# A change to a kernel

A Trainium2 kernel in raw Bass for eight cores. Each change is traced through the code before it is run; then its result is given, and at the end why.

## The inputs

From the reference program:

~~~python
D_MODEL = 1024
BATCH = 4
SEQ = 4096
DEPTH = 1
GLA_HEADS = 4
GLA_DK = D_MODEL // 2
GLA_DV = D_MODEL
GLA_HEAD_K = GLA_DK // GLA_HEADS
GLA_HEAD_V = GLA_DV // GLA_HEADS
GATE_RANK = 16
GATE_TAU = 16.0
CHUNK = 64
CONV_WIDTH = D_MODEL
CONV_K = 3
D_FF = 4 * D_MODEL
EPS = 1e-6
N_MOD = 6
SPLITS = [GLA_DK, GLA_DK, GLA_DV, GLA_DV, GATE_RANK,
          CONV_WIDTH, CONV_WIDTH, CONV_WIDTH, D_MODEL, D_MODEL]
IN_WIDTH = sum(SPLITS)
SPLIT_IDX = [int(s) for s in np.cumsum(SPLITS)[:-1]]
kernel_name = "hybrid_gla_shortconv_adaln_block"
def setup_inputs(seed: int = 0) -> dict:
    key = jax.random.key(seed)
    ks = jax.random.split(key, 20)
    L, D = DEPTH, D_MODEL
    nrm = lambda k, shape, s: jax.random.normal(k, shape, jnp.float32) * s
    return {
        "x": jax.random.normal(ks[0], (BATCH, SEQ, D), jnp.float32),
        "c": jax.random.normal(ks[1], (BATCH, D), jnp.float32),
        "w_ada": nrm(ks[2], (L, D, N_MOD * D), 0.2 * D ** -0.5),
        "b_ada": nrm(ks[3], (L, N_MOD * D), 0.02),
        "norm1_w": 1.0 + nrm(ks[4], (L, D), 0.02),
        "w_in": nrm(ks[5], (L, D, IN_WIDTH), D ** -0.5),
        "w_gate_up": nrm(ks[6], (L, GATE_RANK, GLA_DK), GATE_RANK ** -0.5),
        "b_gate": nrm(ks[7], (L, GLA_DK), 0.02),
        "gla_norm_w": 1.0 + nrm(ks[8], (L, GLA_HEAD_V), 0.02),
        "conv_w": nrm(ks[9], (L, CONV_K, CONV_WIDTH), CONV_K ** -0.5),
        "w_proj_a": nrm(ks[10], (L, GLA_DV, D), GLA_DV ** -0.5),
        "w_proj_b": nrm(ks[11], (L, CONV_WIDTH, D), CONV_WIDTH ** -0.5),
        "w_out": nrm(ks[12], (L, D, D), D ** -0.5),
        "norm2_w": 1.0 + nrm(ks[13], (L, D), 0.02),
        "w_mlp1": nrm(ks[14], (L, D, D_FF), D ** -0.5),
        "w_mlp2": nrm(ks[15], (L, D_FF, D), D_FF ** -0.5),
        "final_norm_w": 1.0 + nrm(ks[16], (D,), 0.02),
    }
~~~

## The kernel

This version passes the check below. Parts that the changes do not touch are left out, as marked.

~~~python
import numpy as np
from contextlib import ExitStack
import concourse.bass as bass
import concourse.mybir as mybir
from concourse.bass_utils import run_bass_kernel_spmd
F32 = mybir.dt.float32
BF16 = mybir.dt.bfloat16
AF = mybir.ActivationFunctionType
ALU = mybir.AluOpType
D = 1024
TOK = 2048
NW = 5
NTMP = 6
EPS = 1e-6
Q0, K0, V0, G0, LR0, CB0, CC0, CX0, GA0, GB0 = 0, 512, 1024, 2048, 3072, 3088, 4112, 5136, 6160, 7184
C_CT, C_BADA, C_N1, C_N2, C_CW, C_GNW, C_FLAG, C_BG, NCONST = 0, 8, 40, 48, 56, 80, 82, 84, 88
BLK = 256
class Ev:
    __slots__ = ("eng", "sem", "val", "know", "dma")
    def __init__(self, eng, sem, val, know, dma):
        self.eng, self.sem, self.val, self.know, self.dma = eng, sem, val, know, dma
class Prog:
    ENGS = ("pe", "act", "dve", "pool", "sp")
    def __init__(self):
# ... lines 25 to 29 left out
        self.readers = {}
    def op(self, eng, fn, reads=(), writes=(), dma=None):
        deps = []
        is_dma = dma is not None
        for k in reads:
            ev = self.last_w.get(k)
            if ev is not None:
                deps.append(ev)
        for k in writes:
            ev = self.last_w.get(k)
            if ev is not None and (is_dma or ev.dma or ev.eng != eng or eng != "pe"):
                deps.append(ev)
            for ev in self.readers.get(k, ()):
                if is_dma or ev.dma or ev.eng != eng or eng != "pe":
                    deps.append(ev)
        kn = self.know[eng]
        waits = {}
        for ev in sorted(dict.fromkeys(deps), key=lambda ev: -ev.val):
            if kn.get(ev.sem, 0) >= ev.val:
                continue
            waits[ev.sem] = max(waits.get(ev.sem, 0), ev.val)
            for s_, v_ in ev.know.items():
                if kn.get(s_, 0) < v_:
                    kn[s_] = v_
        if fn is None:
            self.streams[eng].append((list(waits.items()), None, None, 0))
            return
        if is_dma:
            sem = dma
            self.dcnt[sem] = self.dcnt.get(sem, 0) + 16
            val = self.dcnt[sem]
            amt = 16
        else:
            sem = "E_" + eng
            self.cnt[eng] += 1
            val = self.cnt[eng]
            amt = 1
        evk = dict(kn)
        evk[sem] = val
        ev = Ev(eng, sem, val, evk, is_dma)
        for k in reads:
            self.readers.setdefault(k, []).append(ev)
        for k in writes:
            self.last_w[k] = ev
            self.readers[k] = []
        self.streams[eng].append((list(waits.items()), fn, sem, amt))
    def sems(self):
        s = {"E_" + e for e in self.ENGS}
        s |= set(self.dcnt.keys())
        return sorted(s)
class Buf:
    def __init__(self, nc, base, name, shape, dt, off):
        self.t = nc.alloc_sbuf_tensor_at(name, [128] + list(shape), dt, offset=base + off)
        self.es = 4 if dt == F32 else 2
        self.off = off
        self.n = int(np.prod(shape))
    def k(self, *spans):
        out = []
        for a, n in (spans or ((0, self.n),)):
            lo, hi = self.off + a * self.es, self.off + (a + n) * self.es
            out += [("S", i) for i in range(lo // BLK, (hi + BLK - 1) // BLK)]
        return out
def plan():
    p = [("ada", i) for i in range(4)] + [("k", 0), ("q", 0), ("v", 0), ("v", 1)]
    for m in range(8):
        p += [("c", m), ("ada", 4 + m)]
    p += [("g", 0), ("g", 1)] + [("m", m) for m in range(8)] + [("o", 0), ("o", 1)]
    for qd in range(4):
        p += [("w1", 2 * qd), ("w1", 2 * qd + 1), ("w2", 2 * qd), ("w2", 2 * qd + 1)]
    return p
def weave(*lists):
    tot = [max(sum(c for c, _ in l), 1e-9) for l in lists]
    pos = [0] * len(lists)
# ... lines 103 to 109 left out
def build_nc():
    nc = bass.Bass("TRN2", target_bir_lowering=False)
    def din(name, shape):
        return nc.dram_tensor(name, shape, F32, kind="ExternalInput").ap()
    x_cur = din("x_cur", [16, 128, D])
    x_prev = din("x_prev", [16, 128, D])
    W = {
# ... lines 117 to 127 left out
    out_d = nc.dram_tensor("out", [TOK, D], F32, kind="ExternalOutput").ap()
    with ExitStack() as es:
        def sb(name, shape, dt):
            return es.enter_context(nc.sbuf_tensor(name, shape, dt))
# ... lines 132 to 144 left out
        modT = sb("modT", [128, 32], F32)
        a1T = sb("a1T", [128, 8], F32)
        a2T = sb("a2T", [128, 8], F32)
        ss = sb("ss", [128, 4], F32)
        lnv = sb("lnv", [128, 4], F32)
        rstd = sb("rstd", [128, 4], F32)
# ... lines 151 to 161 left out
        KB = 1024
# ... lines 163 to 165 left out
        def B(name, shape, dt, off):
            return Buf(nc, base, name, shape, dt, off)
        hT = B("hT", [4, 8, 512], BF16, oA)
        Mb = B("Mb", [4, 1024], BF16, oA + 16 * KB)
        MT = B("MT", [8, 512], BF16, oA + 24 * KB)
        h32T = B("h32T", [8, 128], F32, oA + 8 * KB)
        w32q = B("w32q", [8, 512], F32, oB)
        w32k = B("w32k", [8, 512], F32, oB + 16 * KB)
        ogT = B("ogT", [4, 8, 512], BF16, oB)
        xb = B("xb", [4, 1024], F32, oC)
# ... lines 176 to 182 left out
        xn32 = B("xn32", [1024], F32, oD)
# ... lines 184 to 195 left out
        on = [B(f"on{i}", [4, 256], BF16, oF + 10 * KB + i * 2 * KB) for i in range(2)]
# ... lines 197 to 201 left out
        psf = [es.enter_context(nc.psum_tensor(f"psf{i}", [128, 512], F32)) for i in range(8)]
        psb = [p_[:, :].bitcast(BF16) for p_ in psf]
        P = Prog()
        def A(out, in_, func, r, w, **kw):
            P.op("act", lambda e: e.activation(out=out, in_=in_, func=func, **kw), r, w)
        def Vtt(out, a, b, op, r, w):
            P.op("dve", lambda e: e.tensor_tensor(out=out, in0=a, in1=b, op=op), r, w)
        def Vts(out, a, s1, s2, op0, op1, r, w):
            P.op("dve", lambda e: e.tensor_scalar(out=out, in0=a, scalar1=s1, scalar2=s2, op0=op0, op1=op1), r, w)
        def Vsmul(out, a, s, r, w):
            P.op("dve", lambda e: e.tensor_scalar_mul(out=out, in0=a, scalar1=s), r, w)
        def Vsadd(out, a, s, r, w):
            P.op("dve", lambda e: e.tensor_scalar_add(out=out, in0=a, scalar1=s), r, w)
        def Vstt(out, a, s, b, op0, op1, r, w, **kw):
            P.op("dve", lambda e: e.scalar_tensor_tensor(out=out, in0=a, scalar=s, in1=b, op0=op0, op1=op1, **kw), r, w)
        def Vcopy(out, a, r, w):
            P.op("dve", lambda e: e.tensor_copy(out=out, in_=a), r, w)
        def Vscan(out, d0, d1, r, w):
            P.op("dve", lambda e: e.tensor_tensor_scan(out=out, data0=d0, data1=d1, initial=0.0, op0=ALU.mult, op1=ALU.add), r, w)
        def MM(mms, r, w):
            def fn(e):
                ins = None
                for (o, l, rh, st, sp_) in mms:
                    ins = e.matmul(out=o, lhsT=l, rhs=rh, start=st, stop=sp_)
                return ins
            P.op("pe", fn, r, w)
        def TR(trs, r, w, idn=None):
            idn = ident if idn is None else idn
            def fn(e):
                ins = None
                for (o, i) in trs:
                    ins = e.transpose(out=o, in_=i, identity=idn[:, :])
                return ins
            P.op("pe", fn, list(r) + ["ident"], w)
        rr = {}
        def bank(pool=(0, 1, 2, 3, 4, 5, 6, 7)):
            i = rr.get(pool, 0)
            rr[pool] = i + 1
            b = pool[i % len(pool)]
            return psf[b], [("ps", b)], psb[b]
        ti = [0]
        def tmp():
            i = ti[0] % NTMP
            ti[0] += 1
            return tmps[i].t, tmps[i].k()
        plan_ = plan()
        wi = [0]
        wd = [0]
        def rec_load(j):
            name, i = plan_[j]
            n = 3072 if name == "c" else 4096
            src, dst = W[name][i], wsl[j % NW][:, 0:n]
            P.op("pool", lambda e: e.dma_start(out=dst, in_=src), [], [("w", j % NW)], dma=f"w{j % NW}")
        def use(name, i):
            j = wi[0]
            wi[0] += 1
            assert plan_[j] == (name, i), (plan_[j], name, i)
            n = 3072 if name == "c" else 4096
            kc = {"c": 24, "m": 32}.get(name, 8)
            return wsl[j % NW][:, 0:n].rearrange("p (k c) -> p k c", k=kc), ("w", j % NW)
        def done_w(n=1):
            for _ in range(n):
                j = wd[0] + NW
                wd[0] += 1
                if j < len(plan_):
                    rec_load(j)
        def hk(t, kc=None):
            return hT.k((t * 4096, 4096)) if kc is None else hT.k((t * 4096 + kc * 512, 512))
        flag_ap = cst[:, C_FLAG:C_FLAG + 1]
        cT = cst[:, C_CT:C_CT + 8]
        def xload(i, dst=xb, sub=4):
            src = x_prev if i < 4 else x_cur
            for s in range(4):
                c = (i % 4) * 4 + s
                d = s if dst is xb else c
                P.op("sp", lambda e, c=c, d=d: e.dma_start(out=dst.t[:, d, :], in_=src[c]), [],
                     dst.k((d * 1024, 1024)), dma=f"x{d}")
        P.op("sp", lambda e: e.dma_start(out=cst[:, :], in_=consts_d), [], ["cst"], dma="c0")
        xload(0)
        P.op("sp", lambda e: e.dma_start(out=wg[0:16, :], in_=wga_d), [], ["wg"], dma="c1")
        for j in range(4):
            rec_load(j)
        P.op("pool", lambda e: e.dma_start(out=wlr[:, :, :].rearrange("p k c -> p (k c)"), in_=wlr_d), [], ["wlr"], dma="c7")
        rec_load(4)
        P.op("pool", lambda e: e.memset(identf[:, :], 0.0), [], ["identf"])
        P.op("pool", lambda e: e.affine_select(out=identf[:, :], in_=identf[:, :], pattern=[[-1, 128]],
                                               compare_op=ALU.not_equal, fill=1.0, base=0, channel_multiplier=1),
             ["identf"], ["identf"])
        P.op("pool", lambda e: e.memset(cmask[:, :], 1.0), [], ["cmask"])
        P.op("pool", lambda e: e.affine_select(out=cmask[:, :], in_=cmask[:, :], pattern=[[1, 128]],
                                               compare_op=ALU.is_ge, fill=0.0, base=0, channel_multiplier=-1),
# ... lines 293 to 297 left out
        for s in range(4):
            P.op("pool", lambda e, s=s: e.memset(smask[:, s * 128:s * 128 + 1], 0.0), ["smask"], ["smask"])
        A(ce[:, :], cT, AF.Exp, ["cst"], ["ce"], scale=-1.0)
        Vcopy(ident[:, :], identf[:, :], ["identf"], ["ident"])
        Vsadd(ce[:, :], ce[:, :], 1.0, ["ce"], ["ce"])
        P.op("dve", lambda e: e.reciprocal(out=ce[:, :], in_=ce[:, :]), ["ce"], ["ce"])
        Vtt(cact[:, :], ce[:, :], cT, ALU.mult, ["ce", "cst"], ["cact"])
        Vcopy(cact_bf[:, :], cact[:, :], ["cact"], ["cactbf"])
        Vsmul(nbg[:, :], cst[:, C_BG:C_BG + 4], -1.0, ["cst"], ["nbg"])
        def ada(ci):
            wt, wk = use("ada", ci)
            fm = {0: 0, 1: 0, 2: 1, 3: 1, 6: 2, 7: 2, 8: 3, 9: 3}
            p_, pk, _ = bank()
            if ci in fm:
                j0 = fm[ci] * 8 + (ci % 2) * 4
                MM([(p_[:, jj:jj + 1], wt[:, kc, jj * 128:(jj + 1) * 128], cact_bf[:, kc:kc + 1], kc == 0, kc == 7)
                    for jj in range(4) for kc in range(8)], [wk, "cactbf"], pk)
                Vtt(modT[:, j0:j0 + 4], p_[:, 0:4], cst[:, C_BADA + j0:C_BADA + j0 + 4], ALU.add,
                    pk + ["cst"], [("modT", j0)])
            else:
                b_ = gb[0] if ci in (4, 5) else gb[1]
                o = (ci % 2) * 512
                MM([(p_[:, :], cbm.t[:, kc, :], wt[:, kc, :], kc == 0, kc == 7) for kc in range(8)], [wk] + cbm.k(), pk)
                Vtt(b_.t[:, o:o + 512], p_[:, :], b_.t[:, o:o + 512], ALU.add, pk + b_.k((o, 512)), b_.k((o, 512)))
            done_w()
        def mod_finish(which):
            sc0, nw0, dst, key = (8, C_N1, a1T, "a1T") if which == 1 else (24, C_N2, a2T, "a2T")
            Vsadd(dst[:, :], modT[:, sc0:sc0 + 8], 1.0, [("modT", sc0), ("modT", sc0 + 4)], [key])
            Vtt(dst[:, :], dst[:, :], cst[:, nw0:nw0 + 8], ALU.mult, [key, "cst"], [key])
        ALLB = (0, 1, 2, 3, 4, 5, 6, 7)
        DB = (5, 6, 7)
        def xn_of(i):
            return xns[i % 2] if i < 5 else xns[1]
        def slot_of(i):
            return 2 + i % 2 if i < 4 else i - 4
        def norm(i):
            xn = xn_of(i)
            for s in range(4):
                A(xn.t[:, s, :], xb.t[:, s, :], AF.Square, xb.k((s * 1024, 1024)), xn.k((s * 1024, 1024)) + [("ss", s)],
                  accum_out=ss[:, s:s + 1])
                A(lnv[:, s:s + 1], ss[:, s:s + 1], AF.Ln, [("ss", s)], [("lnv", s)], scale=1.0 / D, bias=EPS)
                A(rstd[:, s:s + 1], lnv[:, s:s + 1], AF.Exp, [("lnv", s)], [("rstd", s)], scale=-0.5)
                Vsmul(xn.t[:, s, :], xb.t[:, s, :], rstd[:, s:s + 1], xb.k((s * 1024, 1024)) + [("rstd", s)],
                      xn.k((s * 1024, 1024)))
                if i == 4 and s == 0:
                    Vsmul(xn32.t[:, :], xb.t[:, 0, :], rstd[:, 0:1], xb.k((0, 1024)) + [("rstd", 0)], xn32.k())
            if i < 7:
                xload(i + 1)
        def tr_piece(i, kc, pool):
            xn, sl = xn_of(i), slot_of(i)
            def f():
                _, pk, pb = bank(pool)
                TR([(pb[:, s * 128:(s + 1) * 128], xn.t[:, s, kc * 128:(kc + 1) * 128]) for s in range(4)], xn.k(), pk)
                rd = pk + ["a1T", ("modT", 0), ("modT", 4)]
                if kc % 2:
                    Vts(hT.t[:, sl, kc, :], pb[:, 0:512], a1T[:, kc:kc + 1], modT[:, kc:kc + 1], ALU.mult, ALU.add,
                        rd, hk(sl, kc))
                else:
                    A(hT.t[:, sl, kc, :], pb[:, 0:512], AF.Identity, rd, hk(sl, kc), scale=a1T[:, kc:kc + 1],
                      bias=modT[:, kc:kc + 1])
            return (0.25, f)
        def lr_piece(i, pool):
            sl = slot_of(i)
            def f():
                p_, pk, _ = bank(pool)
                MM([(p_[0:16, :], wlr[:, kc, :], hT.t[:, sl, kc, :], kc == 0, kc == 7) for kc in range(8)],
                   ["wlr"] + hk(sl), pk)
                lr_, lk = tmp()
                A(lr_[0:16, :], p_[0:16, :], AF.Copy, pk, lk)
                lrp[0] = (lr_, lk)
            return (1.73, f)
        e2p = {}
        lrp = {}
        def gate_pieces(i, pool):
            prev = i < 4
            def f(h):
                p_, pk, _ = bank(pool)
                lr_, lk = lrp[0]
                MM([(p_[:, :], wg[0:16, h * 128:(h + 1) * 128], lr_[0:16, :], True, True)], ["wg"] + lk, pk)
                z, zk = tmp()
                A(z[:, :], p_[:, :], AF.Exp, pk + ["nbg"], zk, scale=-1.0, bias=nbg[:, h:h + 1])
                A(z[:, :], z[:, :], AF.Ln, zk, zk, bias=1.0)
                bk = Bt.k((h * 512, 512))
                if prev:
                    Vscan(Bt.t[:, h, :], done1[:, 0:1].to_broadcast([128, 512]), z[:, :], zk + ["done1"], bk)
                    Vts(nb[:, h:h + 1], Bt.t[:, h, 511:512], -1.0 / 16.0, None, ALU.mult, ALU.bypass, bk, [("nb", h)])
                else:
                    Vscan(Bt.t[:, h, :], smask[:, :], z[:, :], zk + ["smask"], bk)
            def g(h):
                e2, e2k = tmp()
                A(e2[:, :], Bt.t[:, h, :], AF.Exp, Bt.k((h * 512, 512)) + [("nb", h)], e2k, scale=1.0 / 16.0,
                  bias=nb[:, h:h + 1])
                e2p[h] = (e2, e2k)
            def last():
                if prev:
                    g(2)
                    g(3)
                    A(dP[:, :], nb[:, :], AF.Exp, [("nb", h) for h in range(4)], ["dP"])
                else:
                    A(dec[i % 2][:, :].rearrange("p (h s) -> p h s", h=4),
                      Bt.t[:, :, :].rearrange("p h (s c) -> p h s c", s=4)[:, :, :, 127:128].rearrange("p h s c -> p h (s c)"),
                      AF.Exp, Bt.k(), [("dec", i % 2)], scale=-1.0 / 16.0)
            def piece(h):
                def run():
                    f(h)
                    if prev and h >= 2:
                        g(h - 2)
                    if h == 3:
                        last()
                return run
            return [(1.2, piece(h)) for h in range(4)]
        wk_, wkk = None, None
        def kprev(i, h):
            sl = slot_of(i)
            def f():
                p_, pk, _ = bank(ALLB)
                MM([(p_[:, :], wk_[:, kc, h * 128:(h + 1) * 128], hT.t[:, sl, kc, :], kc == 0, kc == 7) for kc in range(8)],
                   [wkk] + hk(sl), pk)
                e2, e2k = e2p[h]
                Vstt(kdT[0].t[:, h, :], p_[:, :], 1.0, e2[:, :], ALU.mult, ALU.mult, pk + e2k,
                     kdT[0].k((h * 512, 512)) + [("ksp", h)], accum_out=ksp[:, h:h + 1])
            return (1.73, f)
        def ktr(par, h, pool, eng="dve"):
            def f():
                _, pk, pb = bank(pool)
                TR([(pb[:, s * 128:(s + 1) * 128], kdT[par].t[:, h, s * 128:(s + 1) * 128]) for s in range(4)],
                   kdT[par].k((h * 512, 512)), pk)
                if eng == "dve":
                    Vcopy(ke[par].t[:, h, :], pb[:, 0:512], pk, ke[par].k((h * 512, 512)))
                else:
                    A(ke[par].t[:, h, :], pb[:, 0:512], AF.Copy, pk, ke[par].k((h * 512, 512)))
            return (0.25, f)
        def m_piece(i, h, n):
            xn = xn_of(i)
            def f():
                p_, pk, _ = bank(ALLB)
                MM([(p_[:, :], ke[0].t[:, h, s * 128:(s + 1) * 128], xn.t[:, s, n * 512:(n + 1) * 512], s == 0, s == 3)
                    for s in range(4)], ke[0].k((h * 512, 512)) + xn.k(), pk)
                mk = Mf.k((h * 1024 + n * 512, 512))
                Vstt(Mf.t[:, h, n * 512:(n + 1) * 512], Mf.t[:, h, n * 512:(n + 1) * 512], dP[:, h:h + 1], p_[:, :],
                     ALU.mult, ALU.add, mk + pk + ["dP"], mk)
                if h == 0 and n == 0:
                    Vtt(ks[:, :], ks[:, :], dP[:, :], ALU.mult, ["ks", "dP"], ["ks"])
                    Vtt(ks[:, :], ks[:, :], ksp[:, :], ALU.add, ["ks"] + [("ksp", h_) for h_ in range(4)], ["ks"])
            return (0.86, f)
        def run(ps):
            for _, f in ps:
                f()
        norm(0)
        for ci in range(4):
            ada(ci)
        mod_finish(1)
        Vcopy(sh_bf[:, :], modT[:, 0:8], [("modT", 0), ("modT", 4)], ["shbf"])
        run([tr_piece(0, kc, ALLB) for kc in range(8)])
        norm(1)
        run([lr_piece(0, ALLB)])
        run(gate_pieces(0, ALLB))
        wk_, wkk = use("k", 0)
        for i in range(4):
            if i == 2:
                P.op("sp", lambda e: e.dma_start(out=w32q.t[:, :, :].rearrange("p k c -> p (k c)"), in_=W["q"][0]), [], w32q.k(), dma="c5")
                P.op("sp", lambda e: e.dma_start(out=w32k.t[:, :, :].rearrange("p k c -> p (k c)"), in_=W["k"][0]), [], w32k.k(), dma="c6")
            run([kprev(i, h) for h in range(4)])
            run([tr_piece(i + 1, kc, ALLB) for kc in range(8)])
            if i == 3:
                Vcopy(hTh[:, :, :], hT.t[:, slot_of(3), :, 510:512], hk(slot_of(3)), ["hTh"])
            run([ktr(0, h, ALLB, "act" if h % 2 else "dve") for h in range(4)])
            ms = [m_piece(i, h, n) for h in range(4) for n in range(2)]
            run(ms[0:4])
            run([lr_piece(i + 1, ALLB)])
            run(ms[4:6])
            run(gate_pieces(i + 1, ALLB))
            run(ms[6:8])
            norm(i + 2)
        wq, wqk = use("q", 0)
        wv = [use("v", n) for n in range(2)]
        def special_front():
            for half in range(2):
                p_, pk, _ = bank(DB)
                TR([(p_[:, j * 128:(j + 1) * 128], xn32.t[:, (half * 4 + j) * 128:(half * 4 + j + 1) * 128]) for j in range(4)],
                   xn32.k() + ["identf"], pk, idn=identf)
                for j in range(4):
                    kc = half * 4 + j
                    Vts(h32T.t[:, kc, :], p_[:, j * 128:(j + 1) * 128], a1T[:, kc:kc + 1], modT[:, kc:kc + 1],
                        ALU.mult, ALU.add, pk + ["a1T", ("modT", 0), ("modT", 4)], h32T.k((kc * 128, 128)))
        def q_piece(t, h):
            par = t % 2
            def f():
                E1, E1k = tmp()
                A(E1[:, :], Bt.t[:, h, :], AF.Exp, Bt.k((h * 512, 512)), E1k, scale=-1.0 / 16.0)
                p_, pk, _ = bank(DB)
                hs = slice(h * 128, (h + 1) * 128)
                MM([(p_[:, :], wq[:, kc, hs], hT.t[:, t, kc, :], kc == 0, kc == 7) for kc in range(8)], [wqk] + hk(t), pk)
                if t == 0:
                    MM([(p_[:, 0:128], w32q.t[:, kc, hs], h32T.t[:, kc, :], kc == 0, kc == 7) for kc in range(8)],
                       w32q.k() + h32T.k(), pk)
                Vstt(qdT[par].t[:, h, :], p_[:, :], 128.0 ** -0.5, E1[:, :], ALU.mult, ALU.mult, pk + E1k,
                     qdT[par].k((h * 512, 512)))
                if t == 0:
                    Vstt(qd32.t[:, h, :], p_[:, 0:128], 128.0 ** -0.5, E1[:, 0:128], ALU.mult, ALU.mult, pk + E1k,
                         qd32.k((h * 128, 128)))
            return (1.73, f)
        def k_piece(t, h):
            par = t % 2
            def f():
                e2, e2k = tmp()
                A(e2[:, :], Bt.t[:, h, :], AF.Exp, Bt.k((h * 512, 512)), e2k, scale=1.0 / 16.0)
                p_, pk, _ = bank(DB)
                hs = slice(h * 128, (h + 1) * 128)
                MM([(p_[:, :], wk_[:, kc, hs], hT.t[:, t, kc, :], kc == 0, kc == 7) for kc in range(8)], [wkk] + hk(t), pk)
                if t == 0:
                    MM([(p_[:, 0:128], w32k.t[:, kc, hs], h32T.t[:, kc, :], kc == 0, kc == 7) for kc in range(8)],
                       w32k.k() + h32T.k(), pk)
                Vtt(kdT[par].t[:, h, :], p_[:, :], e2[:, :], ALU.mult, pk + e2k, kdT[par].k((h * 512, 512)))
                if t == 0:
                    Vtt(kd32.t[:, h, :], p_[:, 0:128], e2[:, 0:128], ALU.mult, pk + e2k, kd32.k((h * 128, 128)))
            return (1.73, f)
        def v_piece(t, n, s):
            vb = v_sb[t % 2]
            def f():
                p_, pk, _ = bank(DB)
                wv_, wvk = wv[n]
                MM([(p_[:, :], hT.t[:, t, kc, s * 128:(s + 1) * 128], wv_[:, kc, :], kc == 0, kc == 7) for kc in range(8)],
                   [wvk] + hk(t), pk)
                o = vb.t[:, s, n * 512:(n + 1) * 512]
                vk = vb.k((s * 1024 + n * 512, 512))
                if s % 2 == 0:
                    Vcopy(o, p_[:, :], pk, vk)
                else:
                    A(o, p_[:, :], AF.Copy, pk, vk)
            return (1.73, f)
        def m_cast():
            for h in range(4):
                if h % 2:
                    Vcopy(Mb.t[:, h, :], Mf.t[:, h, :], Mf.k((h * 1024, 1024)), Mb.k((h * 1024, 1024)))
                else:
                    A(Mb.t[:, h, :], Mf.t[:, h, :], AF.Copy, Mf.k((h * 1024, 1024)), Mb.k((h * 1024, 1024)))
        def s0_pieces():
            def shw(n):
                def f():
                    p_, pk, _ = bank(DB)
                    MM([(p_[0:1, :], sh_bf[:, kc:kc + 1], wv[n][0][:, kc, :], kc == 0, kc == 7) for kc in range(8)],
                       ["shbf", wv[n][1]], pk)
                    A(shv.t[0:1, n, :], p_[0:1, :], AF.Copy, pk, shv.k((n * 512, 512)))
                return (1.73, f)
            def ksrow():
                p_, pk, _ = bank(DB)
                MM([(p_[0:1, h * 128:(h + 1) * 128], ks[:, h:h + 1], identf[:, :], True, True) for h in range(4)],
                   ["ks", "identf"], pk)
                A(ksr.t[0:1, :], p_[0:1, :], AF.Copy, pk, ksr.k())
            def tr(kc):
                def f():
                    _, pk, pb = bank(DB)
                    TR([(pb[:, h * 128:(h + 1) * 128], Mb.t[:, h, kc * 128:(kc + 1) * 128]) for h in range(4)], Mb.k(), pk)
                    rd = pk + ["a1T"]
                    if kc % 2:
                        Vsmul(MT.t[:, kc, :], pb[:, 0:512], a1T[:, kc:kc + 1], rd, MT.k((kc * 512, 512)))
                    else:
                        A(MT.t[:, kc, :], pb[:, 0:512], AF.Copy, rd, MT.k((kc * 512, 512)), scale=a1T[:, kc:kc + 1])
                return (0.25, f)
            def st(hp):
                def f():
                    p_, pk, _ = bank(DB)
                    mms = []
                    for j in range(2):
                        h = hp * 2 + j
                        o = p_[:, j * 256:(j + 1) * 256]
                        mms += [(o, MT.t[:, kc, h * 128:(h + 1) * 128], wv[h // 2][0][:, kc, (h % 2) * 256:(h % 2) * 256 + 256],
                                 kc == 0, False) for kc in range(8)]
                        mms.append((o, ksr.t[0:1, h * 128:(h + 1) * 128],
                                    shv.t[0:1, h // 2, (h % 2) * 256:(h % 2) * 256 + 256], False, True))
                    MM(mms, MT.k() + [wv[hp][1]] + ksr.k() + shv.k(), pk)
                    sk = S32.k((hp * 512, 512))
                    Vsmul(S32.t[:, hp * 2:hp * 2 + 2, :].rearrange("p h c -> p (h c)"), p_[:, :], flag_ap, pk + ["cst"], sk)
                    A(S_bf[0].t[:, hp * 2:hp * 2 + 2, :], S32.t[:, hp * 2:hp * 2 + 2, :], AF.Copy, sk,
                      S_bf[0].k((hp * 512, 512)))
                return (2.0, f)
            return ([shw(0), shw(1), (0.3, ksrow)] + [tr(kc) for kc in range(8)] + [st(0), st(1)])
        def gla_pieces(t):
# ... lines 577 to 579 left out
            def phaseA(s):
                cs = slice(s * 128, (s + 1) * 128)
                g = t * 4 + s
                def f():
                    p_, pk, _ = bank((0,))
                    if g == 0:
                        MM([(p_[:, h * 128:(h + 1) * 128], kd32.t[:, h, :], qd32.t[:, h, :], True, True) for h in range(4)],
                           kd32.k() + qd32.k(), pk)
                    else:
                        MM([(p_[:, h * 128:(h + 1) * 128], kdT[par].t[:, h, cs], qdT[par].t[:, h, cs], True, True)
                            for h in range(4)], kdT[par].k() + qdT[par].k(), pk)
                    sc = scb[g % 2]
                    Vtt(sc.t[:, :].rearrange("p (h c) -> p h c", h=4), p_[:, :].rearrange("p (h c) -> p h c", h=4),
                        cmask[:, :].unsqueeze(1).to_broadcast([128, 4, 128]), ALU.mult, pk + ["cmask"], sc.k())
                return (0.25, f)
            def phaseU(s):
                cs = slice(s * 128, (s + 1) * 128)
                g = t * 4 + s
                def f():
                    pts = []
                    for hp in range(2):
                        pt, ptk, _ = bank((1, 2))
                        MM([(pt[:, j * 256:(j + 1) * 256], ke[par].t[:, hp * 2 + j, cs],
                             v_.t[:, s, (hp * 2 + j) * 256:(hp * 2 + j + 1) * 256], True, True) for j in range(2)],
                           ke[par].k((hp * 1024, 1024)) + v_.k((s * 1024, 1024)), ptk)
                        pts.append((pt, ptk))
                    for h in range(4):
                        pt, ptk = pts[h // 2]
                        dk, d_ap = (["done1"], done1[:, h:h + 1]) if g == 0 else (
                            [("dec", (g - 1) // 4 % 2)], dec[(g - 1) // 4 % 2][:, h * 4 + (g - 1) % 4:h * 4 + (g - 1) % 4 + 1])
                        sk = S32.k((h * 256, 256))
                        Vstt(S32.t[:, h, :], S32.t[:, h, :], d_ap, pt[:, (h % 2) * 256:(h % 2 + 1) * 256], ALU.mult, ALU.add,
                             sk + ptk + dk, sk)
                    if g < 15:
                        for h in range(4):
                            A(S_bf[(g + 1) % 2].t[:, h, :], S32.t[:, h, :], AF.Copy, S32.k((h * 256, 256)) + [("dec", par)],
                              S_bf[(g + 1) % 2].k((h * 256, 256)), scale=dec[par][:, h * 4 + s:h * 4 + s + 1])
                return (0.45, f)
            def phaseO(s):
                cs = slice(s * 128, (s + 1) * 128)
                g = t * 4 + s
                def f():
                    sc, Sb, o_ = scb[g % 2], S_bf[g % 2], on[g % 2]
                    pos = []
                    for hp in range(2):
                        po, pok, _ = bank((3, 4))
                        mms = []
                        for j in range(2):
                            h = hp * 2 + j
                            mms.append((po[:, j * 256:(j + 1) * 256], sc.t[:, h * 128:(h + 1) * 128],
                                        v_.t[:, s, h * 256:(h + 1) * 256], True, False))
                            mms.append((po[:, j * 256:(j + 1) * 256], qdT[par].t[:, h, cs], Sb.t[:, h, :], False, True))
                        MM(mms, sc.k() + v_.k((s * 1024, 1024)) + qdT[par].k() + Sb.k((hp * 512, 512)), pok)
                        pos.append((po, pok))
                    i0 = s * 4
                    for h in range(4):
                        po, pok = pos[h // 2]
                        A(o_.t[:, h, :], po[:, (h % 2) * 256:(h % 2 + 1) * 256], AF.Square, pok,
                          o_.k((h * 256, 256)) + [("sso", i0 + h)], accum_out=sso[:, i0 + h:i0 + h + 1])
                    A(lno[:, i0:i0 + 4], sso[:, i0:i0 + 4], AF.Ln, [("sso", i0 + h) for h in range(4)], [("lno", s)],
                      scale=1.0 / 256, bias=EPS)
                    A(rso[:, i0:i0 + 4], lno[:, i0:i0 + 4], AF.Exp, [("lno", s)], [("rso", s)], scale=-0.5)
                    for h in range(4):
                        po, pok = pos[h // 2]
                        Vsmul(o_.t[:, h, :], po[:, (h % 2) * 256:(h % 2 + 1) * 256], rso[:, i0 + h:i0 + h + 1],
                              pok + [("rso", s)], o_.k((h * 256, 256)))
                return (0.9, f)
            def phaseT(s):
                g = t * 4 + s
                def f():
                    o_ = on[g % 2]
                    _, pk, pb = bank((0,))
                    TR([(pb[:, kc * 128:(kc + 1) * 128], o_.t[:, kc // 2, (kc % 2) * 128:(kc % 2) * 128 + 128]) for kc in range(8)],
                       o_.k(), pk)
                    Vcopy(ogT.t[:, t, :, s * 128:(s + 1) * 128], pb[:, :].rearrange("p (k c) -> p k c", k=8), pk,
                          [x for kc in range(8) for x in ogT.k((t * 4096 + kc * 512 + s * 128, 128))])
                return (0.45, f)
            out = [phaseA(0), phaseU(0)]
            for s in range(4):
                if s + 1 < 4:
                    out.append(phaseA(s + 1))
                out.append(phaseO(s))
                if s + 1 < 4:
                    out.append(phaseU(s + 1))
                if s >= 1:
                    out.append(phaseT(s - 1))
            return out + [phaseT(3)]
        def dense(t):
            qk = []
            for h in range(4):
                qk += [q_piece(t, h), k_piece(t, h)]
                if h >= 1:
                    qk.append(ktr(t % 2, h - 1, DB))
            vs = [v_piece(t, n, s) for n in range(2) for s in range(4)]
            out = qk + [vs[0], ktr(t % 2, 3, DB), vs[1]]
            if t < 3:
                i = t + 5
                out += [tr_piece(i, 0, DB), tr_piece(i, 1, DB), vs[2], tr_piece(i, 2, DB), tr_piece(i, 3, DB), vs[3],
                        tr_piece(i, 4, DB), tr_piece(i, 5, DB), vs[4], tr_piece(i, 6, DB), tr_piece(i, 7, DB), vs[5],
                        vs[6], lr_piece(i, DB), vs[7]]
                if i < 7:
                    out.append((0.01, lambda: norm(i + 1)))
                out += gate_pieces(i, DB)
            else:
                out += vs[2:]
            return out
        m_cast()
        special_front()
        d0 = dense(0)
        weave(d0[0:11], [])
        weave(d0[11:], s0_pieces())
        for t in range(1, 4):
            weave(gla_pieces(t - 1), dense(t))
        done_w(4)
        def cw_ap(m, j):
            c = C_CW + m * 3 + j
            return cst[:, c:c + 1]
        ubi = [0]
        cw = {}
        def conv_piece(m, t, pool):
            def f():
                if t == 0:
                    cw[m] = use("c", m)
                wc, wck = cw[m]
                if t == 0:
                    ph, phk, _ = bank(pool)
                    MM([(ph[:, 0:2], wc[:, kc, :], hTh[:, kc, :], kc == 0, kc == 7) for kc in range(8)]
                       + [(ph[:, 2:4], wc[:, 8 + kc, :], hTh[:, kc, :], kc == 0, kc == 7) for kc in range(8)],
                       [wck, "hTh"], phk)
                    th, thk = tmp()
                    A(th[:, 0:2], ph[:, 0:2], AF.Copy, phk, thk)
                    Vtt(th[:, 2:4], th[:, 0:2], ph[:, 2:4], ALU.mult, thk + phk, thk)
                    u0 = ub[ubi[0] % 3]
                    Vsmul(u0.t[:, 0:2], th[:, 2:4], flag_ap, thk + ["cst"], u0.k())
                pc, pck, _ = bank(pool)
                MM([(pc[:, :], wc[:, kc, :], hT.t[:, t, kc, :], kc == 0, kc == 7) for kc in range(8)], [wck] + hk(t), pck)
                px, pxk, _ = bank(pool)
                MM([(px[:, :], wc[:, 8 + kc, :], hT.t[:, t, kc, :], kc == 0, kc == 7) for kc in range(8)], [wck] + hk(t), pxk)
                pb_, pbk, _ = bank(pool)
                MM([(pb_[:, :], wc[:, 16 + kc, :], hT.t[:, t, kc, :], kc == 0, kc == 7) for kc in range(8)], [wck] + hk(t), pbk)
                c_, ck = tmp()
                A(c_[:, :], pc[:, :], AF.Copy, pck, ck)
                u = ub[ubi[0] % 3]
                ubi[0] += 1
                Vtt(u.t[:, 2:514], c_[:, :], px[:, :], ALU.mult, ck + pxk, u.k())
                if t < 3:
                    un = ub[ubi[0] % 3]
                    A(un.t[:, 0:2], u.t[:, 512:514], AF.Copy, u.k(), un.k())
                a_, ak = tmp()
                A(a_[:, :], u.t[:, 2:514], AF.Copy, u.k() + ["cst"], ak, scale=cw_ap(m, 2))
                Vstt(a_[:, :], u.t[:, 1:513], cw_ap(m, 1), a_[:, :], ALU.mult, ALU.add, u.k() + ["cst"] + ak, ak)
                Vstt(a_[:, :], u.t[:, 0:512], cw_ap(m, 0), a_[:, :], ALU.mult, ALU.add, u.k() + ["cst"] + ak, ak)
                Vtt(cbuT.t[:, t, m, :], a_[:, :], pb_[:, :], ALU.mult, ak + pbk, cbuT.k((t * 4096 + m * 512, 512)))
                if t == 3:
                    done_w()
            return (5.2, f)
        def ada_piece(ci):
            def f():
                if ci == 4:
                    for kc in range(8):
                        Vsmul(cbm.t[:, kc, :], cact[:, kc:kc + 1].to_broadcast([128, 128]), 1.0, ["cact"], cbm.k((kc * 128, 128)))
                    for b in range(2):
                        P.op("sp", lambda e, b=b: e.dma_start(out=gb[b].t[:, :], in_=bgb_d[:, b * D:(b + 1) * D]), [],
                             gb[b].k(), dma=f"c{2 + b}")
                ada(ci)
                if ci == 9:
                    mod_finish(2)
            return (1.9, f)
        cps = []
        for m in range(8):
            pool = DB if m < 2 else ALLB
            cps += [conv_piece(m, t, pool) for t in range(4)] + [ada_piece(4 + m)]
        weave(gla_pieces(3), cps[0:8])
        run(cps[8:])
        wgs = [use("g", n) for n in range(2)]
        for m in range(8):
            wg_, wgk = wgs[m // 4]
            for t in range(4):
                p_, pk, _ = bank()
                MM([(p_[:, :], wg_[:, kc, (m % 4) * 128:(m % 4) * 128 + 128], hT.t[:, t, kc, :], kc == 0, kc == 7) for kc in range(8)],
                   [wgk] + hk(t), pk)
                g_, gk = tmp()
                A(g_[:, :], p_[:, :], AF.Silu, pk, gk)
                ok = ogT.k((t * 4096 + m * 512, 512))
                Vstt(ogT.t[:, t, m, :], ogT.t[:, t, m, :], cst[:, C_GNW + m % 2:C_GNW + m % 2 + 1], g_[:, :],
                     ALU.mult, ALU.mult, ok + gk + ["cst"], ok)
            if m % 4 == 3:
                done_w()
        for m in range(8):
            wm, wmk = use("m", m)
            for t in range(4):
# ... lines 771 to 773 left out
                pga, pgak, _ = bank()
                MM([(pga[:, :], wm[:, 8 + kc, :], hT.t[:, t, kc, :], kc == 0, kc == 7) for kc in range(8)], [wmk] + hk(t), pgak)
                ra, rak = tmp()
                A(ra[:, :], pga[:, :], AF.Sigmoid, pgak, rak)
                Vtt(ra[:, :], ra[:, :], pya[:, :], ALU.mult, rak + pyak, rak)
                pyb, pybk, _ = bank()
                MM([(pyb[:, :], wm[:, 16 + kc, :], cbuT.t[:, t, kc, :], kc == 0, kc == 7) for kc in range(8)],
                   [wmk] + cbuT.k((t * 4096, 4096)), pybk)
                pgb, pgbk, _ = bank()
                MM([(pgb[:, :], wm[:, 24 + kc, :], hT.t[:, t, kc, :], kc == 0, kc == 7) for kc in range(8)], [wmk] + hk(t), pgbk)
                rb, rbk = tmp()
                A(rb[:, :], pgb[:, :], AF.Sigmoid, pgbk, rbk)
                Vtt(rb[:, :], rb[:, :], pyb[:, :], ALU.mult, rbk + pybk, rbk)
                Vtt(zT.t[:, t, m, :], ra[:, :], rb[:, :], ALU.add, rak + rbk, zT.k((t * 4096 + m * 512, 512)))
            done_w()
        for i in range(4, 8):
            xload(i, dst=x1)
        wo = [use("o", n) for n in range(2)]
        def x1k(s, n=None):
            return x1.k((s * 1024, 1024)) if n is None else x1.k((s * 1024 + n * 512, 512))
        def add_x1(s, n, p_, pk, g_):
            t_, tk = tmp()
            Vtt(t_[:, :], p_[:, :], g_.t[:, n * 512:(n + 1) * 512], ALU.mult, pk + g_.k((n * 512, 512)), tk)
            Vtt(x1.t[:, s, n * 512:(n + 1) * 512], x1.t[:, s, n * 512:(n + 1) * 512], t_[:, :], ALU.add, x1k(s, n) + tk, x1k(s, n))
        def sumsq(s, jout, jk):
            j = s % 4
            A(jout, x1.t[:, s, :], AF.Square, x1k(s), jk + [("ss", j)], accum_out=ss[:, j:j + 1])
            A(lnv[:, j:j + 1], ss[:, j:j + 1], AF.Ln, [("ss", j)], [("lnv", j)], scale=1.0 / D, bias=EPS)
            A(rstd[:, j:j + 1], lnv[:, j:j + 1], AF.Exp, [("lnv", j)], [("rstd", j)], scale=-0.5)
# ... lines 803 to 884 left out
        S = {n: es.enter_context(nc.semaphore(n)) for n in sem_names}
        block = es.enter_context(nc.Block())
        def run_stream(eng_name):
            def body(e):
                for (waits, fn, sem, amt) in P.streams[eng_name]:
                    for (s_, v_) in waits:
                        e.wait_ge(S[s_], v_)
                    if fn is not None:
                        fn(e).then_inc(S[sem], amt)
            return body
# ... lines 895 to 900 left out
_NC = None
def kernel(x, c, w_ada, b_ada, norm1_w, w_in, w_gate_up, b_gate, gla_norm_w, conv_w,
# ... lines 903 to 909 left out
    pa, pb = f(w_proj_a)[0], f(w_proj_b)[0]
    def cols(w, c0, n):
        return w[:, c0:c0 + n].reshape(8, 128, n).transpose(1, 0, 2)
    def chunks(w, c0, m):
        return np.ascontiguousarray(np.stack([cols(w, c0 + i * 512, 512).reshape(128, 4096) for i in range(m)]))
# ... lines 915 to 941 left out
    if _NC is None:
        _NC = build_nc()
# ... lines 944 to 961 left out
~~~

## The check

Each version is built for the chip and then run in the instruction-level simulator with its race detector on. The run must end, and the outputs must be finite and agree with the reference within bounds. A version can fail by a data race, a semaphore race, a deadlock, NaN or inf, wrong values, a read of memory that it has not written, or a refusal by the build. The simulator fills memory that was never written with NaN and refuses most reads of bytes that still belong to an earlier tile. The race detector takes semaphore waits and drains, with what follows from them, as order. Queue order serves between TensorE's matmuls and transposes, except in the row-tile case below; on another engine it does not order a compute instruction's write after an earlier compute instruction's read, whatever the distance. It also counts as data races, when nothing orders them, two engines on one PSUM bank and 32-partition quadrant, reads included; two matmuls from different row tiles of one tiling mode into one bank and quadrant; and two Pool instructions in which different Q7 cores both read or both write the same 16 partitions, the cores being counted from each operand's start partition. A wait on an engine's compute instruction covers its earlier compute instructions. Most reads of SBUF or PSUM bytes last written under another tensor's name are refused, padding included.

## Change 1, to the kernel above

~~~diff
--- before.py
+++ after.py
@@ -247,11 +247,11 @@
         plan_ = plan()
         wi = [0]
         wd = [0]
-        def rec_load(j):
+        def rec_load(j, after=()):
             name, i = plan_[j]
             n = 3072 if name == "c" else 4096
             src, dst = W[name][i], wsl[j % NW][:, 0:n]
-            P.op("pool", lambda e: e.dma_start(out=dst, in_=src), [], [("w", j % NW)], dma=f"w{j % NW}")
+            P.op("pool", lambda e: e.dma_start(out=dst, in_=src), list(after), [("w", j % NW)], dma=f"w{j % NW}")
         def use(name, i):
             j = wi[0]
             wi[0] += 1
@@ -259,22 +259,22 @@
             n = 3072 if name == "c" else 4096
             kc = {"c": 24, "m": 32}.get(name, 8)
             return wsl[j % NW][:, 0:n].rearrange("p (k c) -> p k c", k=kc), ("w", j % NW)
-        def done_w(n=1):
+        def done_w(n=1, after=()):
             for _ in range(n):
                 j = wd[0] + NW
                 wd[0] += 1
                 if j < len(plan_):
-                    rec_load(j)
+                    rec_load(j, after)
         def hk(t, kc=None):
             return hT.k((t * 4096, 4096)) if kc is None else hT.k((t * 4096 + kc * 512, 512))
         flag_ap = cst[:, C_FLAG:C_FLAG + 1]
         cT = cst[:, C_CT:C_CT + 8]
-        def xload(i, dst=xb, sub=4):
+        def xload(i, dst=xb, after=()):
             src = x_prev if i < 4 else x_cur
             for s in range(4):
                 c = (i % 4) * 4 + s
                 d = s if dst is xb else c
-                P.op("sp", lambda e, c=c, d=d: e.dma_start(out=dst.t[:, d, :], in_=src[c]), [],
+                P.op("sp", lambda e, c=c, d=d: e.dma_start(out=dst.t[:, d, :], in_=src[c]), list(after),
                      dst.k((d * 1024, 1024)), dma=f"x{d}")
         P.op("sp", lambda e: e.dma_start(out=cst[:, :], in_=consts_d), [], ["cst"], dma="c0")
         xload(0)
@@ -319,7 +319,6 @@
                 o = (ci % 2) * 512
                 MM([(p_[:, :], cbm.t[:, kc, :], wt[:, kc, :], kc == 0, kc == 7) for kc in range(8)], [wk] + cbm.k(), pk)
                 Vtt(b_.t[:, o:o + 512], p_[:, :], b_.t[:, o:o + 512], ALU.add, pk + b_.k((o, 512)), b_.k((o, 512)))
-            done_w()
         def mod_finish(which):
             sc0, nw0, dst, key = (8, C_N1, a1T, "a1T") if which == 1 else (24, C_N2, a2T, "a2T")
             Vsadd(dst[:, :], modT[:, sc0:sc0 + 8], 1.0, [("modT", sc0), ("modT", sc0 + 4)], [key])
@@ -330,19 +329,27 @@
             return xns[i % 2] if i < 5 else xns[1]
         def slot_of(i):
             return 2 + i % 2 if i < 4 else i - 4
-        def norm(i):
+        def sq(i, s):
+            if i < 6:
+                j_, jk = hT.t[:, 1, 0:2, :].rearrange("p k c -> p (k c)"), hT.k((4096, 1024))
+            else:
+                j_, jk = tmp()
+                j_ = j_[:, :].bitcast(BF16)
+            A(j_, xb.t[:, s, :], AF.Square, xb.k((s * 1024, 1024)), jk + [("ss", s)],
+              accum_out=ss[:, s:s + 1])
+            if s == 3:
+                A(lnv[:, :], ss[:, :], AF.Ln, [("ss", s_) for s_ in range(4)], ["lnv"], scale=1.0 / D, bias=EPS)
+                A(rstd[:, :], lnv[:, :], AF.Exp, ["lnv"], ["rstd"], scale=-0.5)
+        def xscale(i, s):
             xn = xn_of(i)
-            for s in range(4):
-                A(xn.t[:, s, :], xb.t[:, s, :], AF.Square, xb.k((s * 1024, 1024)), xn.k((s * 1024, 1024)) + [("ss", s)],
-                  accum_out=ss[:, s:s + 1])
-                A(lnv[:, s:s + 1], ss[:, s:s + 1], AF.Ln, [("ss", s)], [("lnv", s)], scale=1.0 / D, bias=EPS)
-                A(rstd[:, s:s + 1], lnv[:, s:s + 1], AF.Exp, [("lnv", s)], [("rstd", s)], scale=-0.5)
-                Vsmul(xn.t[:, s, :], xb.t[:, s, :], rstd[:, s:s + 1], xb.k((s * 1024, 1024)) + [("rstd", s)],
-                      xn.k((s * 1024, 1024)))
-                if i == 4 and s == 0:
-                    Vsmul(xn32.t[:, :], xb.t[:, 0, :], rstd[:, 0:1], xb.k((0, 1024)) + [("rstd", 0)], xn32.k())
-            if i < 7:
-                xload(i + 1)
+            Vsmul(xn.t[:, s, :], xb.t[:, s, :], rstd[:, s:s + 1], xb.k((s * 1024, 1024)) + ["rstd"],
+                  xn.k((s * 1024, 1024)))
+            if i == 4 and s == 0:
+                Vsmul(xn32.t[:, :], xb.t[:, 0, :], rstd[:, 0:1], xb.k((0, 1024)) + ["rstd"], xn32.k())
+        def sq_piece(i, s):
+            return (0.01, lambda: sq(i, s))
+        def xs_piece(i, s):
+            return (0.01, lambda: xscale(i, s))
         def tr_piece(i, kc, pool):
             xn, sl = xn_of(i), slot_of(i)
             def f():
@@ -443,32 +450,56 @@
         def run(ps):
             for _, f in ps:
                 f()
-        norm(0)
+        for s in range(4):
+            sq(0, s)
+        for s in range(4):
+            xscale(0, s)
+        hold = []
+        for kp in range(4):
+            _, pk, pb = bank()
+            TR([(pb[:, j * 512 + s * 128:j * 512 + (s + 1) * 128], xn_of(0).t[:, s, (kp * 2 + j) * 128:(kp * 2 + j + 1) * 128])
+                for j in range(2) for s in range(4)], xn_of(0).k(), pk)
+            hold.append((pb, pk))
         for ci in range(4):
             ada(ci)
+        xload(1, after=[("w", 3)])
         mod_finish(1)
+        for kc in range(8):
+            pb, pk = hold[kc // 2]
+            o = pb[:, kc % 2 * 512:(kc % 2 + 1) * 512]
+            rd = pk + ["a1T", ("modT", 0), ("modT", 4)]
+            if kc % 2:
+                Vts(hT.t[:, 2, kc, :], o, a1T[:, kc:kc + 1], modT[:, kc:kc + 1], ALU.mult, ALU.add, rd, hk(2, kc))
+            else:
+                A(hT.t[:, 2, kc, :], o, AF.Identity, rd, hk(2, kc), scale=a1T[:, kc:kc + 1], bias=modT[:, kc:kc + 1])
         Vcopy(sh_bf[:, :], modT[:, 0:8], [("modT", 0), ("modT", 4)], ["shbf"])
-        run([tr_piece(0, kc, ALLB) for kc in range(8)])
-        norm(1)
         run([lr_piece(0, ALLB)])
         run(gate_pieces(0, ALLB))
         wk_, wkk = use("k", 0)
+        for s in range(4):
+            sq(1, s)
+        for s in range(4):
+            xscale(1, s)
         for i in range(4):
-            if i == 2:
-                P.op("sp", lambda e: e.dma_start(out=w32q.t[:, :, :].rearrange("p k c -> p (k c)"), in_=W["q"][0]), [], w32q.k(), dma="c5")
-                P.op("sp", lambda e: e.dma_start(out=w32k.t[:, :, :].rearrange("p k c -> p (k c)"), in_=W["k"][0]), [], w32k.k(), dma="c6")
+            xload(i + 2)
+            if i < 2:
+                done_w(1, xb.k())
+            elif i == 2:
+                done_w(2, xb.k())
+                P.op("sp", lambda e: e.dma_start(out=w32q.t[:, :, :].rearrange("p k c -> p (k c)"), in_=W["q"][0]), xb.k(),
+                     w32q.k(), dma="c5")
+                P.op("sp", lambda e: e.dma_start(out=w32k.t[:, :, :].rearrange("p k c -> p (k c)"), in_=W["k"][0]), xb.k(),
+                     w32k.k(), dma="c6")
             run([kprev(i, h) for h in range(4)])
             run([tr_piece(i + 1, kc, ALLB) for kc in range(8)])
             if i == 3:
                 Vcopy(hTh[:, :, :], hT.t[:, slot_of(3), :, 510:512], hk(slot_of(3)), ["hTh"])
             run([ktr(0, h, ALLB, "act" if h % 2 else "dve") for h in range(4)])
             ms = [m_piece(i, h, n) for h in range(4) for n in range(2)]
-            run(ms[0:4])
-            run([lr_piece(i + 1, ALLB)])
-            run(ms[4:6])
-            run(gate_pieces(i + 1, ALLB))
-            run(ms[6:8])
-            norm(i + 2)
+            gs = gate_pieces(i + 1, ALLB)
+            run(ms[0:3] + [lr_piece(i + 1, ALLB)] + ms[3:4])
+            run([sq_piece(i + 2, 0), ms[4], gs[0], gs[1], sq_piece(i + 2, 1), ms[5], gs[2], gs[3], sq_piece(i + 2, 2)])
+            run(ms[6:8] + [sq_piece(i + 2, 3)] + [xs_piece(i + 2, s) for s in range(4)])
         wq, wqk = use("q", 0)
         wv = [use("v", n) for n in range(2)]
         def special_front():
@@ -639,11 +670,18 @@
                     A(lno[:, i0:i0 + 4], sso[:, i0:i0 + 4], AF.Ln, [("sso", i0 + h) for h in range(4)], [("lno", s)],
                       scale=1.0 / 256, bias=EPS)
                     A(rso[:, i0:i0 + 4], lno[:, i0:i0 + 4], AF.Exp, [("lno", s)], [("rso", s)], scale=-0.5)
+                    st[s] = pos
+                return (0.9, f)
+            def phaseN(s):
+                g = t * 4 + s
+                i0 = s * 4
+                def f():
+                    o_ = on[g % 2]
                     for h in range(4):
-                        po, pok = pos[h // 2]
+                        po, pok = st[s][h // 2]
                         Vsmul(o_.t[:, h, :], po[:, (h % 2) * 256:(h % 2 + 1) * 256], rso[:, i0 + h:i0 + h + 1],
                               pok + [("rso", s)], o_.k((h * 256, 256)))
-                return (0.9, f)
+                return (0.01, f)
             def phaseT(s):
                 g = t * 4 + s
                 def f():
@@ -659,10 +697,11 @@
                 if s + 1 < 4:
                     out.append(phaseA(s + 1))
                 out.append(phaseO(s))
+                if s >= 1:
+                    out.append(phaseT(s - 1))
                 if s + 1 < 4:
                     out.append(phaseU(s + 1))
-                if s >= 1:
-                    out.append(phaseT(s - 1))
+                out.append(phaseN(s))
             return out + [phaseT(3)]
         def dense(t):
             qk = []
@@ -671,17 +710,26 @@
                 if h >= 1:
                     qk.append(ktr(t % 2, h - 1, DB))
             vs = [v_piece(t, n, s) for n in range(2) for s in range(4)]
-            out = qk + [vs[0], ktr(t % 2, 3, DB), vs[1]]
-            if t < 3:
-                i = t + 5
-                out += [tr_piece(i, 0, DB), tr_piece(i, 1, DB), vs[2], tr_piece(i, 2, DB), tr_piece(i, 3, DB), vs[3],
-                        tr_piece(i, 4, DB), tr_piece(i, 5, DB), vs[4], tr_piece(i, 6, DB), tr_piece(i, 7, DB), vs[5],
-                        vs[6], lr_piece(i, DB), vs[7]]
-                if i < 7:
-                    out.append((0.01, lambda: norm(i + 1)))
-                out += gate_pieces(i, DB)
-            else:
-                out += vs[2:]
+            i = t + 5
+            if t == 3:
+                return qk + [vs[0], ktr(t % 2, 3, DB)] + vs[1:]
+            tr = [tr_piece(i, kc, DB) for kc in range(8)]
+            gs = gate_pieces(i, DB)
+            nx = i < 7
+            out = [(0.01, lambda: xload(i + 1))] if nx else []
+            out += qk + [vs[0], ktr(t % 2, 3, DB), tr[0], tr[1], vs[1], tr[2], tr[3], vs[2], tr[4], tr[5], vs[3], tr[6], tr[7]]
+            out += [sq_piece(i + 1, 0)] if nx else []
+            out += [vs[4]]
+            out += [sq_piece(i + 1, 1)] if nx else []
+            out += [lr_piece(i, DB)]
+            out += [sq_piece(i + 1, 2)] if nx else []
+            out += [vs[5], gs[0]]
+            out += [sq_piece(i + 1, 3)] if nx else []
+            out += [gs[1], vs[6]]
+            out += [xs_piece(i + 1, s) for s in range(2)] if nx else []
+            out += [gs[2], gs[3]]
+            out += [xs_piece(i + 1, s) for s in range(2, 4)] if nx else []
+            out += [vs[7]]
             return out
         m_cast()
         special_front()
@@ -742,6 +790,7 @@
                         P.op("sp", lambda e, b=b: e.dma_start(out=gb[b].t[:, :], in_=bgb_d[:, b * D:(b + 1) * D]), [],
                              gb[b].k(), dma=f"c{2 + b}")
                 ada(ci)
+                done_w()
                 if ci == 9:
                     mod_finish(2)
             return (1.9, f)
~~~

### Trace

1. Hunks in order.
- `rec_load`, `done_w`, `xload` gain `after`: extra read keys on weight and x DMAs.
- `done_w()` leaves `ada`.
- `norm` splits into `sq` (junk into `hT` slot 1 or a bf16 view of a tmp; `ss`, keys `"lnv"`, `"rstd"`) and `xscale` (`xn`, `xn32`).
- Prologue: transposes of tile 0 held in four banks across `ada(0..3)`, evacuated into `hT` slot 2; `xload(1)` after `("w", 3)`.
- Loop `i`: `xload(i + 2)`, `done_w`, `c5`/`c6` after `xb.k()`, pieces reordered.
- `phaseO` splits off `phaseN` through `st[s]`; banks 3, 4; `on`.
- Order of phaseT, phaseU, phaseN.
- `dense` reordered: `xload`, `sq`, `xs`, `tr`, `gs`.
- `done_w()` added in `ada_piece`.

2. Prologue banks. `bank()` has the default pool `(0,...,7)`, equal to `ALLB`, so both share one counter. `hold` takes banks 0 to 3, and `ada(0..3)` takes 4 to 7. Does anything overwrite a held bank? The next call is `lr_piece(0)`, bank 0, recorded after the evacuation, and its write key makes it wait on the readers. Each held bank receives 8 transposes of 128 bf16 columns: 1024 × 2 = 2048 bytes, the full bank. Every run starts on an even column with even length, so all elements land in place.

3. Evacuation of the held banks. `pb, pk = hold[kc // 2]`, `o = pb[:, kc % 2 * 512:(kc % 2 + 1) * 512]`.
- kc=0: ScalarE `Identity` reads bank 0, columns 0:512, all 128 partitions, and writes `hk(2, 0)`.
- kc=1: VectorE `Vts` reads bank 0, columns 512:1024, all 128 partitions, and writes `hk(2, 1)`.
- kc=6 and 7: the same pair on bank 3.

The removed `tr_piece(0, kc, ALLB)` gave each kc its own bank with a single reader. Now two engines read each bank.

4. Does anything order the kc=1 read after the kc=0 read? In `Prog.op`, a read key adds only `self.last_w.get(k)`; `self.readers` is consulted only under `for k in writes`. The read list is `rd = pk + ["a1T", ("modT", 0), ("modT", 4)]`.
- `("ps", 0)`: last writer is the `TR` on PE.
- `"a1T"`: last writer is the `Vtt` of `mod_finish(1)` on DVE.
- `modT` keys: last writers are the DVE `Vtt` in `ada(0)` and `ada(1)`.

None of these is the ScalarE read.

5. Can the write keys order them? `hk(2, 0)` covers elements 8192 to 8703, bytes oA+16384 to oA+17408. `hk(2, 1)` covers oA+17408 to oA+18432. With oA a multiple of 256 the blocks are disjoint. The value of oA sits in omitted lines; the printed offsets are all whole KB. No earlier writer or reader exists on these blocks, because the `sq(0, s)` junk lies at bytes oA+8192 to oA+10240.

6. Can earlier DVE waits carry the order? The DVE instruction before kc=1 is the `Vtt` of `mod_finish`, recorded before the kc=0 activation. DVE's latest wait on `E_act` is for `"rstd"` in `xscale(0, 0)`, which precedes that activation. In the other direction, the kc=0 activation waits on `E_dve` only up to `a1T`, which precedes the kc=1 `Vts`. Both instructions are released by the same `a1T` increment and nothing separates them. The Trainium skill, page "PSUM — Partial Sum Buffer", states that a ScalarE read and a VectorE read of one bank and quadrant collide even on disjoint columns. The check counts that pairing as a data race. The pair on bank 0 is unordered, as are those on banks 1, 2 and 3.

7. Faults before that point?
- `sq(0, s)` writes `hT[:, 1, 0:2, :]`, 1024 contiguous bf16, matching `hT.k((4096, 1024))`. Successive writes on ACT wait on each other, since `eng != "pe"` keeps same-engine dependencies.
- `Ln` reads all four `("ss", s_)` after s=3, and `rstd` follows through `"lnv"`.
- `xload(1)` waits on the `w3` DMA (value 16) and on the `xb` readers of tile 0. All are recorded earlier, so no cycle forms, and each `x{d}` DMA waits out its predecessor through the same write keys.

The prologue is ordered up to the evacuation.

8. Weight ring. Preloaded are j=0..4. Loop i=0 loads j=5 into slot 0, i=1 loads j=6, and i=2 loads j=7 and 8 into slots 2 and 3. That is four loads, as before, all recorded before `use("q", 0)` and waiting on the `ada` matmuls that read those slots. `done_w(4)` then loads j=9..12. In `ada_piece` the call follows `ada(ci)` directly, so that sequence is unchanged.

9. `xb` lifetime. Loop trip i loads tile i+2 at the top and consumes it at the bottom. `xscale(1)` precedes `xload(2)`; trip 3 handles tile 5. `xs_piece(i + 2)` overwrites `xns[i % 2]` after `ms[6:8]`, its last readers, and the write keys hold it. In `dense(0)`, `xload(6)` comes first, `tr` reads tile 5 in `xns[1]`, and `xs(6)` follows `tr[7]`. `dense(2)` has `nx` false.

10. Junk and aliases. For i<6 the junk is `hT` slot 1, which is not filled until `tr(5)` in `dense(0)`. `h32T` at oA+8 KB overlaps it, is written in `special_front` after `sq(5)` through shared block keys, and is read under its own name by `qk` before `tr[0]`. In `d0`, entry 0 is now `xload`, so `d0[0:11]` ends at `k_piece(0, 3)`, the last `h32T` reader.

11. Tmp ring, `NTMP = 6`. In the loop `sq` takes no tmp (i+2 ≤ 5), so the `e2p` ring count is unchanged. In `dense`, `lr_` takes slot n, then sq2 n+1, gs0 n+2, sq3 n+3, gs1 n+4, gs2 n+5. In gs3 the matmul reads `lr_` before `tmp()` returns slot n again, so `lr_` survives exactly long enough.

12. Changed keys. The later `sumsq` uses `("lnv", j)` and `("rstd", j)` on bytes last touched under `"lnv"` and `"rstd"`. The last `xscale(7)` on DVE precedes many DVE results that ACT waits on, and a wait covers earlier instructions of that engine.

13. `phaseN`. The binding of `st` in `gla_pieces` is left out with lines 577 to 579, as are parts of `weave`; no verdict rests on them. Banks 3 and 4 are reallocated only at `phaseO(s + 1)`, after `phaseN(s)`. The DVE reads wait on `("rso", s)`, which follows the ACT squares of those banks. `phaseT(s - 1)` follows `phaseN(s - 1)` and reads the other `on` parity.

14. Weighing. The one fault shown by printed lines is in steps 3 to 6: ScalarE and VectorE read the same held PSUM bank with no wait between them. The missing order is in the program itself, so it holds on every schedule, and it arises in the prologue before any later hunk runs. The remaining places close. The expected result is a data race on bank 0 between the kc=0 activation and the kc=1 `Vts`.

Verdict before the run: it fails with a data race (chance of passing: 5 in 100).

### Result

The version failed with a data race.

~~~text
PsumBankConflict: PSUM bank conflict (core 0): DVE READ(psf0) and the earlier Activation READ(psf0) both use PSUM bank 0, partitions 0-31, and nothing orders them: the earlier instruction is Activation instruction #8 and engine DVE is only synchronized with Activation instructions through #7.
Prior Instruction I-7865 : ACT Activation out=[dt.bfloat16@hT_43_set+8192:[[16384, 128], [1, 512]]] in=[dt.bfloat16@psf0_set:[[1024, 128], [1, 512]], dt.float32@modT_set:[[32, 128], [1, 1]], dt.float32@a1T_set:[[8, 128], [1, 1]], 0] func=ActivationFunctionType.Identity  update:S[E_act]++1
Current Instruction I-9658 : DVE TensorScalarPtr out=[dt.bfloat16@hT_43_set+8704:[[16384, 128], [1, 512]]] in=[dt.bfloat16@psf0_set+512:[[1024, 128], [1, 512]], dt.float32@a1T_set+1:[[8, 128], [1, 1]], dt.float32@modT_set+1:[[32, 128], [1, 1]]] op0=AluOpType.mult reverse0=False op1=AluOpType.add reverse1=False apply_transpose=False is_tensor_scalar_addr=False is_scalar_tensor_tensor=False is_tensor_tensor_scan=False negate_second_output=False  update:S[E_dve]++1
~~~

## Trying a fix

Trace steps 3 to 6 found this fault. The message's Activation instruction #8 reads psf0 at offset 0 (kc=0); the DVE read at psf0+512 is kc=1, and DVE is synchronized only through #7. A repair can give each held bank one reading engine; no other printed place shows this slip.

~~~diff
--- before.py
+++ after.py
@@ -469,5 +469,5 @@
             o = pb[:, kc % 2 * 512:(kc % 2 + 1) * 512]
             rd = pk + ["a1T", ("modT", 0), ("modT", 4)]
-            if kc % 2:
+            if kc // 2 % 2:
                 Vts(hT.t[:, 2, kc, :], o, a1T[:, kc:kc + 1], modT[:, kc:kc + 1], ALU.mult, ALU.add, rd, hk(2, kc))
             else:
~~~

Banks 0 and 2 are now read by ScalarE alone, banks 1 and 3 by VectorE alone, so no pair of engines meets in a held bank. The split stays four and four, the arithmetic and keys are unchanged, and a later matmul still waits for all readers through the bank key. No space or count changes. The remaining risk is a second fault, hidden so far, in the reordered loop, in `dense` or in the unprinted binding of `st`; recounting the rings and buffers found none. Chance of passing: 87 in 100.

The patched version passed the check.

The pass confirms that one reading engine per held bank removes the fault; the patched version was not run on a chip. The patch cures it and adds no wait. One reading engine per bank was not the only possible repair: a wait between the two reads of each bank would also have removed the race. It gives up the alternation of engines within a bank; the split stays four and four and the held transposes stay. No other printed place needs mending. The hunks passed together, so none is proven alone.

## Why change 1 failed

The rule is stated by the check and by the Trainium skill's "PSUM — Partial Sum Buffer": two engines that access one bank and quadrant at the same time collide, reads included, and by that page even on disjoint columns. Before the change, `tr_piece` alternated engines with the same `if kc % 2:` and was protected because each kc called `bank(pool)` and so had one reader. By that page overlapping reads on a chip raise `PSUM_COLLISION` and mostly return wrong data.

The trace in hindsight. Steps 3, 4 and 6 decided it, and they hold. Step 5 rested on the unprinted `oA`; the message settles that, since a block shared by the two `hT` writes would have made the kc=1 instruction wait for the kc=0 one. Step 13 left open the unprinted binding of `st` and parts of `weave`; the pass of the patched version, which differs only in the engine choice, shows that the simulator meets no failure there, nor in the tmp ring of step 11 or the changed keys of step 12. The trace named no second fault, and none appeared.

To carry over. When a change packs several results into one PSUM bank and the evacuation alternates between ScalarE and VectorE, check that one engine alone reads each bank and quadrant, or that a wait orders the two reads; a tracker that orders reads only after writers does not by itself supply one.
